# A change to a kernel

A Trainium2 kernel in Tile for eight cores. Each change is traced through the code before it is run; then its result is given, and at the end why.

## The inputs

From the reference program:

~~~python
D_MODEL = 1024
BATCH = 1
SEQ = 512
DEPTH = 1
RET_HEADS = 4
RET_DK = 128
RET_DV = D_MODEL // RET_HEADS
GDN_HEADS = 4
GDN_DK = 128
GDN_DV = D_MODEL // GDN_HEADS
CHUNK = 64
CONV_K = 4
N_GROUPS = 4
EXPERTS_PER_GROUP = 4
TOP_K = 2
D_FF_EXPERT = 512
ROPE_BASE = 10000.0
NORM_EPS = 1e-6
L2_EPS = 1e-6
N_MOD = 6
RET_QK = RET_HEADS * RET_DK
RET_V = RET_HEADS * RET_DV
GDN_QK = GDN_HEADS * GDN_DK
GDN_V = GDN_HEADS * GDN_DV
IN_WIDTHS = (RET_QK, RET_QK, RET_V, RET_V, GDN_QK, GDN_QK, GDN_V, GDN_V, GDN_HEADS, GDN_HEADS, D_MODEL, D_MODEL)
D_IN = sum(IN_WIDTHS)
F32 = jnp.float32
kernel_name = 'hybrid_retention_gdn_hmoe_block'
_drawn_inputs = setup_float32
def setup_float32(seed: int = 0) -> dict:
    key = jax.random.key(0)
    ks = jax.random.split(key, 20)
    L, G, E, F = DEPTH, N_GROUPS, EXPERTS_PER_GROUP, D_FF_EXPERT
    def nrm(k, shape, scale):
        return jax.random.normal(k, shape, F32) * scale
    dt = jnp.exp(jax.random.uniform(ks[8], (L, GDN_HEADS), F32, math.log(1e-3), math.log(1e-1)))
    return {
        'x': nrm(ks[0], (BATCH, SEQ, D_MODEL), 1.0),
        'c': nrm(ks[1], (BATCH, D_MODEL), 1.0),
        'mod_w': nrm(ks[2], (L, D_MODEL, N_MOD * D_MODEL), 0.5 * D_MODEL ** -0.5),
        'mod_b': nrm(ks[3], (L, N_MOD * D_MODEL), 0.02),
        'norm_mix_w': 1.0 + nrm(ks[4], (L, D_MODEL), 0.02),
        'w_in': nrm(ks[5], (L, D_MODEL, D_IN), D_MODEL ** -0.5),
        'gdn_conv_w': nrm(ks[6], (L, CONV_K, 2 * GDN_QK + GDN_V), CONV_K ** -0.5),
        'gdn_a_log': jnp.log(jax.random.uniform(ks[7], (L, GDN_HEADS), F32, 1.0, 16.0)),
        'gdn_dt_bias': dt + jnp.log(-jnp.expm1(-dt)),
        'gdn_norm_w': 1.0 + nrm(ks[9], (L, GDN_DV), 0.02),
        'w_out': nrm(ks[10], (L, D_MODEL, D_MODEL), D_MODEL ** -0.5),
        'norm_ffn_w': 1.0 + nrm(ks[11], (L, D_MODEL), 0.02),
        'w_group': nrm(ks[12], (L, D_MODEL, G), D_MODEL ** -0.5),
        'b_group': nrm(ks[13], (L, G), 0.01),
        'w_router': nrm(ks[14], (L, D_MODEL, G * E), D_MODEL ** -0.5),
        'b_router': nrm(ks[15], (L, G, E), 0.01),
        'w_gate': nrm(ks[16], (L, G, E, D_MODEL, F), D_MODEL ** -0.5),
        'w_up': nrm(ks[17], (L, G, E, D_MODEL, F), D_MODEL ** -0.5),
        'w_down': nrm(ks[18], (L, G, E, F, D_MODEL), F ** -0.5),
        'norm_out_w': 1.0 + nrm(ks[19], (D_MODEL,), 0.02),
    }
def setup_float32(seed=0):
    import zlib
    import numpy as np
    out = dict(_drawn_inputs(seed))
    spreads = {}
    factors = {'mod_b': 2.874,
     'norm_mix_w': 6.74,
     'gdn_norm_w': 8.0,
     'norm_ffn_w': 5.133,
     'b_group': 8.0,
     'b_router': 56.727,
     'norm_out_w': 7.823}
    for name, (base, spread) in spreads.items():
        noise = np.random.default_rng([zlib.crc32(name.encode()), seed]).standard_normal(out[name].shape)
        drawn = base * np.exp(spread * noise) if base else spread * noise
        out[name] = jnp.asarray(drawn.astype(out[name].dtype))
    for name, factor in factors.items():
        out[name] = (out[name] * factor).astype(out[name].dtype)
    return out
def setup_inputs():
    return {k: jnp.asarray(v).astype(jnp.bfloat16) for k, v in setup_float32(0).items()}
~~~

## The kernel

This version passes the check below. Parts that the changes do not touch are left out, as marked.

~~~python
import ml_dtypes
import numpy as np
import concourse.tile as tile
from concourse import mybir, bass
from concourse.kernels.custom_comms.mesh import (
    tile_mesh_allgather_device,
    tile_mesh_alltoall_device,
)
BF = mybir.dt.bfloat16
F32 = mybir.dt.float32
F16 = mybir.dt.float16
AF = mybir.ActivationFunctionType
ALU = mybir.AluOpType
AX = mybir.AxisListType
G8 = [list(range(8))]
T, D, DT = 512, 1024, 8
EPS = 1e-6
RS = 2.0 ** -6
NEG = -1e30
LN10 = float(np.log(1024.0))
OFF = dict(rq=0, rk=512, rv=1024, rg=2048, gq=3072, gk=3584, gv=4096, gz=5120, ga=6144, gb=6148, gta=6152, gtb=7176)
def input_shard_spec():
    c = ("core_a", "core_b", "hbm")
    return {
        "c": (None, c),
        "mod_w": (None, c, None),
        "w_gate": (None, None, None, None, None),
    }
def _tables():
    k = np.arange(128)
    perm = np.zeros((128, 128))
    perm[(k + 64) % 128, k] = 1.0
    i, j = k[None, :], k[:, None]
    bd = ((i // 16) == (j // 16)).astype(np.float64)
    half = 64
    invf = (1.0 / (np.float32(10000.0) ** (np.arange(half, dtype=np.float32) / np.float32(half)))).astype(np.float32)
    ang = (np.arange(T, dtype=np.float32)[:, None] * invf[None, :]).astype(np.float32).astype(np.float64)
    cos = np.tile(np.cos(ang).T, (2, 1))
    sin = np.concatenate([-np.sin(ang).T, np.sin(ang).T], 0)
    x = np.arange(T)[None, :]
    dm = []
    for h in range(4):
# ... lines 43 to 45 left out
    t["f16"] = np.concatenate([np.eye(128), perm, bd, 1.0 - bd, np.tile(1.0 + k[None, :], (128, 1))], 1).astype(np.float16)
# ... lines 47 to 56 left out
def kernel(tc, ins, outs):
    nc = tc.nc
    SP = nc.sync
    tabs = {n: nc.inline_tensor(a, name="tab_" + n) for n, a in _tables().items()}
    cm = tc.tile_pool(name="const", bufs=1)
    cp = cm.__enter__()
    ent = [cm]
    def pool(name, bufs=1, space=None):
        kw = {} if space is None else dict(space=space)
        m = tc.tile_pool(name=name, bufs=bufs, **kw)
        p = m.__enter__()
        ent.append(m)
        return p
    p1m = tc.tile_pool(name="ph1", bufs=1)
    p1 = p1m.__enter__()
    p0m = tc.tile_pool(name="ph0", bufs=1)
# ... lines 73 to 75 left out
    def tl(shape, dt, name):
        return cur[0].tile(shape, dt, name=name)
    PP = pool("psp", 2, bass.MemoryType.PSUM)
    PG = pool("psg", 4, bass.MemoryType.PSUM)
    PS = pool("pss", 2, bass.MemoryType.PSUM)
    def mm(out, lhsT, rhs, start=True, stop=True):
        return nc.tensor.matmul(out, lhsT, rhs, start=start, stop=stop)
    def pp0():
        return PP.tile([128, 512], F32, name="pp")
    def pg0():
        return PG.tile([128, 512], F32, name="pg")
    def psm0():
        return PS.tile([128, 512], F32, name="pss")
    alc = [pp0, pg0, psm0]
    def pp():
        return alc[0]()
    def pg():
        return alc[1]()
    def psm():
        return alc[2]()
    ET = mybir.EngineType
    def warm(n, w=512):
        p = psm()
        for i in range(n):
            mm(p[:, 0:w], wz[:, 0:128], wz[:].unsqueeze(1).to_broadcast([128, w // 128, 128]))
    order = tc.manual_schedule(engines={ET.Activation, ET.SP, ET.PE, ET.DVE})
    order.__enter__()
# ... lines 103 to 105 left out
    xs = p0.tile([128, 4, D], BF, name="xs")
# ... lines 107 to 111 left out
    nc.gpsimd.dma_start(out=c16[:, 0:128], in_=tabs["f16"][:, 0:128])
    id16, perm, bd1, nbd1, iota = (c16[:, q * 128:(q + 1) * 128] for q in range(5))
    mw = p1.tile([128, 6144], BF, name="mw")
    SP.dma_start(out=mw[:, 0:2048], in_=ins["mod_w"][0, :, 0:2048])
# ... lines 116 to 128 left out
    W = {}
    def wload(n, perv):
        t = pw_[0].tile([128, DT, 128], BF, name="w_" + n)
        off = (pid * 128 + OFF[n]) if perv else (hid * 128 + OFF[n])
        SP.dma_start(out=t[:], in_=ins["w_in"][0, :, bass.ds(SP.snap(off), 128)].rearrange("(a p) c -> p a c", p=128))
        W[n] = t
    wload("gk", False)
    wab = tl([128, DT, 8], BF, "wab")
    SP.dma_start(out=wab[:], in_=ins["w_in"][0, :, 6144:6152].rearrange("(a p) c -> p a c", p=128))
    dtb = tl([128, 8], BF, "dtb")
    nc.gpsimd.memset(dtb[:], 0.0)
    nc.gpsimd.dma_start(out=dtb[:, 0:4], in_=ins["gdn_dt_bias"][0:1, :].to_broadcast([128, 4]))
    alg = tl([128, 4], BF, "alg")
    nc.gpsimd.dma_start(out=alg[:], in_=ins["gdn_a_log"][0:1, :].to_broadcast([128, 4]))
    ohh = tl([128, 4], F32, "ohh")
    SP.dma_start(out=ohh[:], in_=tabs["oh"][bass.ds(hid, 1), :].to_broadcast([128, 4]))
    cw = ins["gdn_conv_w"]
    crow = tl([12, 128], BF, "crow")
    for i, off in ((0, hid * 128), (1, hid * 128 + 512), (2, pid * 128 + 1024)):
        SP.dma_start(out=crow[4 * i:4 * i + 4, :], in_=cw[0, :, bass.ds(SP.snap(off), 128)])
    wload("gq", False)
    wload("gv", True)
    c32 = tl([128, 384], F32, "c32")
    SP.dma_start(out=c32[:], in_=tabs["f32"][:, :])
    id32, triu, pairm = (c32[:, q * 128:(q + 1) * 128] for q in range(3))
    wload("gz", True)
    wload("gtb", True)
    epst = tl([128, 1], F32, "epst")
    nc.vector.memset(epst[:], EPS)
# ... lines 158 to 164 left out
    e0 = tl([128, 1], F32, "e0")
    nc.vector.tensor_scalar(e0[:], ccol[:], -80.0, None, op0=ALU.max)
    nc.scalar.activation(e0[:], e0[:], AF.Exp, scale=-1.0)
    nc.vector.tensor_scalar(e0[:], e0[:], 1.0, None, op0=ALU.add)
    nc.vector.reciprocal(e0[:], e0[:])
    sc = tl([128, 1], F16, "sc")
    nc.vector.tensor_mul(sc[:], e0[:], ccol[:])
    def modsend(lo, n, nm):
        pm = psm()
        for q in range(n):
            mm(pm[:, q:q + 1], mw[:, (lo + q) * 128:(lo + q + 1) * 128], sc[:])
        part = cp.tile([128, n], F32, name="mp" + nm)
        nc.scalar.activation(part[:], pm[:, 0:n], AF.Copy)
        allp = cp.tile([128, 8, n], F32, name="ma" + nm)
        tile_mesh_allgather_device(tc, allp[:], part[:], "R p f -> S p R f", replica_groups=G8)
        return allp
    def modrecv(allp, lo, n, nm):
        m = cp.tile([128, n], F32, name="mod" + nm)
        nc.vector.tensor_reduce(out=m[:], in_=allp[:].rearrange("p r f -> p f r"), axis=AX.X, op=ALU.add)
        nc.vector.tensor_add(m[:], m[:], vcol[:, lo:lo + n])
        return m
    cur[0] = p1
    ss = tl([128, 4], F32, "ss")
    sqj = p0.tile([128, D], BF, name="sqj")
    sqk = p0.tile([128, D], BF, name="sqk")
    xh = p0.tile([128, 4, D], F16, name="xh")
    rstd = tl([128, 4], F32, "rstd")
    ssx = tl([128, 2], F32, "ssx")
    def ssq3():
        nc.scalar.activation(sqj[:, 0:512], xs[:, 3, 0:512], AF.Square, accum_out=ssx[:, 0:1])
        nc.vector.scalar_tensor_tensor(sqk[:, 0:512], xs[:, 3, 512:1024], 1.0, xs[:, 3, 512:1024], op0=ALU.mult, op1=ALU.mult, accum_out=ssx[:, 1:2])
        nc.vector.tensor_add(ss[:, 3:4], ssx[:, 0:1], ssx[:, 1:2])
    def ssq(i):
        if i % 2 == 0:
            nc.scalar.activation(sqj[:], xs[:, i, :], AF.Square, accum_out=ss[:, i:i + 1])
        else:
            nc.vector.scalar_tensor_tensor(sqk[:], xs[:, i, :], 1.0, xs[:, i, :], op0=ALU.mult, op1=ALU.mult, accum_out=ss[:, i:i + 1])
    def xnorm(i):
        nc.scalar.activation(rstd[:, i:i + 2], ss[:, i:i + 2], AF.Ln, scale=1.0 / D, bias=epst[:])
        nc.scalar.activation(rstd[:, i:i + 2], rstd[:, i:i + 2], AF.Exp, scale=-0.5)
        for u in (i, i + 1):
            nc.vector.tensor_scalar(xh[:, u, :], xs[:, u, :], rstd[:, u:u + 1], None, op0=ALU.mult)
    warm(10)
    ssq(0)
    mra = modsend(0, 16, "a")
# ... lines 210 to 212 left out
    ssq3()
    warm(18)
    nc.scalar.activation(rstd[:, 2:4], ss[:, 2:4], AF.Ln, scale=1.0 / D, bias=epst[:])
    nc.scalar.activation(rstd[:, 2:4], rstd[:, 2:4], AF.Exp, scale=-0.5)
    m1 = cp.tile([128, 16], F32, name="moda")
    nc.vector.tensor_reduce(out=m1[:], in_=mra[:].rearrange("p r f -> p f r"), axis=AX.X, op=ALU.add)
    for u in (2, 3):
        nc.vector.tensor_scalar(xh[:, u, :], xs[:, u, :], rstd[:, u:u + 1], None, op0=ALU.mult)
    pv = psm()
    pvb = pv[:].bitcast(BF)
    nc.tensor.transpose(pvb[:, 0:73], vrow[0:73, :], idbf[0:73, 0:73])
    vcol = cp.tile([128, 73], F32, name="vcol")
    nc.scalar.activation(vcol[:], pvb[:, 0:73], AF.Copy)
    gnw = vcol[:, 72:73]
    vNO = cp.tile([128, 4, 64, 2], BF, name="vNO")
    nc.gpsimd.tensor_copy(vNO[:], vcol[:, 64:72].rearrange("p (h q) -> p q h", q=4).unsqueeze(2).to_broadcast([128, 4, 64, 2]))
    nc.vector.tensor_add(m1[:], m1[:], vcol[:, 0:16])
    amod = tl([128, 8], F32, "amod")
    nc.vector.scalar_tensor_tensor(amod[:], m1[:, 8:16], 1.0, vcol[:, 48:56], op0=ALU.add, op1=ALU.mult)
    xmT = tl([128, DT, T], F16, "xmT")
    for d2 in range(4):
        px = pg()
# ... lines 235 to 238 left out
        for q in range(2):
            d = 2 * d2 + q
            if d % 2 == 0 or d == 7:
                nc.vector.tensor_scalar(xmT[:, d, :], pxv[:, q * 512:(q + 1) * 512], amod[:, d:d + 1], m1[:, d:d + 1], op0=ALU.mult, op1=ALU.add)
            else:
                nc.scalar.activation(xmT[:, d, :], pxv[:, q * 512:(q + 1) * 512], AF.Identity, scale=amod[:, d:d + 1], bias=m1[:, d:d + 1])
    p0m.__exit__(None, None, None)
    p3m = tc.tile_pool(name="ph3", bufs=1)
    pw_[0] = p3m.__enter__()
    cur[0] = cp
    wload("rk", False)
    wload("rq", False)
    rope = cp.tile([128, 2, 512], F16, name="rope")
    SP.dma_start(out=rope[:], in_=tabs["rope"][:, :].rearrange("p (a t) -> p a t", a=2))
    cos, sin = rope[:, 0, :], rope[:, 1, :]
    wload("rg", True)
    wload("gta", True)
    wload("rv", True)
    dmh = tl([128, T], F16, "dmh")
    SP.dma_start(out=dmh[:], in_=tabs["dm"][bass.ds(SP.snap(hid * 128), 128), :])
# ... lines 259 to 261 left out
    SP.dma_start(out=xo[:], in_=ins["x"][0, bass.ds(SP.snap(pid * 64), 64), :])
    wo = tl([128, DT, D], BF, "wo")
    for q in range(4):
        SP.dma_start(out=wo[:, 2 * q:2 * q + 2, :], in_=ins["w_out"][0, q * 256:(q + 1) * 256, :].rearrange("(a p) c -> p a c", p=128))
    wrb = tl([128, DT, 20], BF, "wrb")
    SP.dma_start(out=wrb[:, :, 0:4], in_=ins["w_group"][0].rearrange("(a p) c -> p a c", p=128))
    SP.dma_start(out=wrb[:, :, 4:20], in_=ins["w_router"][0].rearrange("(a p) c -> p a c", p=128))
    brb = tl([64, 20], BF, "brb")
    SP.dma_start(out=brb[:, 0:4], in_=ins["b_group"][0:1, :].to_broadcast([64, 4]))
    SP.dma_start(out=brb[:, 4:20], in_=ins["b_router"][0].rearrange("g e -> (g e)").unsqueeze(0).to_broadcast([64, 16]))
    wg, wu, wd = [], [], []
    for e in range(2):
        ge, ee = SP.snap(hid), SP.snap(jid * 2 + e)
        for lst, nm in ((wg, "w_gate"), (wu, "w_up")):
            t = tl([128, DT, 512], BF, f"{nm}{e}")
            for q in range(4):
                SP.dma_start(out=t[:, 2 * q:2 * q + 2, :], in_=ins[nm][0, bass.ds(ge, 1), bass.ds(ee, 1), q * 256:(q + 1) * 256, :].rearrange("g e (a p) f -> p (g e a) f", p=128))
# ... lines 279 to 286 left out
    def mkdiag(a):
        for i in range(4):
            nc.vector.tensor_scalar(diag[:, a, i, :], id16[:], ccv[:, a * 4 + i:a * 4 + i + 1], None, op0=ALU.mult)
    def projh(n, p, hf):
        for k in range(4 * hf, 4 * hf + 4):
            mm(p[:], W[n][:, k, :], xmT[:, k, :], start=(k == 0), stop=(k == DT - 1))
    def projT(n):
        p = pp()
        projh(n, p, 0)
        projh(n, p, 1)
        return p
# ... lines 298 to 302 left out
    def conv(a, n):
        cpz = pp()
        for i in range(4):
            mm(cpz[:], diag[:, a, i, :], raws[n][:, 1 + i:1 + i + T], start=(i == 0), stop=(i == 3))
        return cpz
# ... lines 308 to 311 left out
    for n in range(4):
        for k in range(DT):
            mm(pab[:, n * 8:(n + 1) * 8], xmT[:, k, n * 128:(n + 1) * 128], wab[:, k, :], start=(k == 0), stop=(k == DT - 1))
    xab = tl([128, 4, 8], F32, "xab")
    nc.vector.tensor_tensor(xab[:], pab[:, 0:32].rearrange("p (n e) -> p n e", e=8), dtb[:].unsqueeze(1).to_broadcast([128, 4, 8]), op=ALU.add)
    nc.vector.tensor_tensor(xab[:], xab[:], sg8[:].unsqueeze(1).to_broadcast([128, 4, 8]), op=ALU.mult)
    xabs = tl([128, 4, 8], F32, "xabs")
    nc.vector.scalar_tensor_tensor(xabs[:], xab[:], -1.0, xab[:], op0=ALU.mult, op1=ALU.max)
# ... lines 320 to 326 left out
    nc.vector.tensor_mul(ea[:], ea[:], ohh[:])
    nc.vector.tensor_scalar(ea[:], ea[:], -1.0, None, op0=ALU.mult)
    nohh = tl([128, 4], F32, "nohh")
    nc.vector.tensor_scalar(nohh[:], ohh[:], -1.0, None, op0=ALU.mult)
    sp = tl([128, 4, 8], F32, "sp")
    spa = tl([128, 4, 8], F32, "spa")
    ld = tl([128, 4], F32, "ld")
    lb = tl([128, 4], F32, "lb")
    nc.vector.scalar_tensor_tensor(sp[:], xab[:], 0.0, lnl[:], op0=ALU.max, op1=ALU.add)
    nc.vector.tensor_tensor(spa[:, :, 0:4], sp[:, :, 0:4], ea[:].unsqueeze(1).to_broadcast([128, 4, 4]), op=ALU.mult)
    nc.vector.tensor_reduce(out=ld[:], in_=spa[:, :, 0:4], axis=AX.X, op=ALU.add)
    nc.vector.tensor_tensor(spa[:, :, 4:8], sp[:, :, 4:8], nohh[:].unsqueeze(1).to_broadcast([128, 4, 4]), op=ALU.mult)
    nc.vector.tensor_reduce(out=lb[:], in_=spa[:, :, 4:8], axis=AX.X, op=ALU.add)
    nc.vector.tensor_copy(raws["gq"][:, 4:], p[:])
    pgc = psm()
# ... lines 342 to 351 left out
    cK = tl([128, 4], F32, "cK")
    nc.vector.tensor_scalar(cK[:], g[:, 0:4], -1.0, None, op0=ALU.mult)
    nc.vector.tensor_sub(cols[:, 1, :], g[:, 4:8], g[:, 0:4])
    nc.vector.tensor_copy(cols[:, 2, :], lb[:])
# ... lines 356 to 367 left out
    for n in range(4):
        s = slice(n * 128, (n + 1) * 128)
        mm(pRA[:, s], cols[:, 0, n:n + 1].to_broadcast([128, 128]), id32[:], True, False)
        mm(pRA[:, s], idbf[:], mst[:], False, True)
    pqs = pg()
    mm(pqs[:], onesb[:], qsq[:])
# ... lines 374 to 388 left out
    U = tl([128, T], F16, "U")
# ... lines 390 to 394 left out
    for n in range(4):
        s = slice(n * 128, (n + 1) * 128)
        mm(pRQ2[:, s], g[:, n:n + 1].to_broadcast([128, 128]), id32[:], True, False)
        mm(pRQ2[:, s], idbf[:], mca[:], False, True)
    pt = pg()
    ptv = pt[:].bitcast(F16)
# ... lines 401 to 403 left out
    r4 = lambda t: t.rearrange("p (n t) -> p n t", n=4)
    b4 = lambda t: t.unsqueeze(1).to_broadcast([128, 4, 128])
    Ub = tl([128, T], F16, "Ub")
    nc.vector.tensor_tensor(r4(Ub[:]), r4(U[:]), b4(bd1), op=ALU.mult)
# ... lines 408 to 416 left out
    def bc4(col):
        return col.unsqueeze(2).to_broadcast([128, 4, 128])
    id4 = b4(id16)
    def prod(l, r):
        p = pg()
        for n in range(4):
            s = slice(n * 128, (n + 1) * 128)
            mm(p[:, s], l[:, s], r[:, s])
        return p
    def ev(p, name, eng):
        t = tl([128, T], F16, name)
        if eng == "a":
            nc.scalar.activation(t[:], p[:], AF.Copy)
        else:
            nc.vector.tensor_copy(t[:], p[:])
        return t
    def evadd(p, o, name):
        t = tl([128, T], F16, name)
        nc.vector.tensor_tensor(t[:], p[:], o[:], op=ALU.add)
        return t
    IU = tl([128, T], F16, "IU")
    nc.gpsimd.tensor_tensor(r4(IU[:]), r4(Ub[:]), id4, op=ALU.add)
    eI = tl([128, 4, 128], F16, "eI")
    nc.gpsimd.tensor_tensor(eI[:], id4, bc4(ecol[:, 3, :]), op=ALU.mult)
    ro = {}
    fs = {}
    def f_rope(n, hf):
        if hf == 0:
            fs[n] = pp()
        projh(n, fs[n], hf)
        if hf == 1:
            r = tl([128, T], F16, "rr")
            nc.scalar.activation(r[:], fs[n][:], AF.Copy, scale=1.0 if n == "rk" else 128.0 ** -0.5 * RS)
            fs[n + "r"] = r
    def f_rope2(n):
        r = fs[n + "r"]
        p2 = pp()
        mm(p2[:], perm[:], r[:])
        t1 = tl([128, T], F16, "t1")
        nc.vector.tensor_mul(t1[:], r[:], cos[:])
        t2 = tl([128, T], F16, "t2")
        nc.vector.tensor_tensor(t2[:], p2[:], sin[:], op=ALU.mult)
        o = tl([128, T], F16, "ro" + n)
        nc.vector.tensor_add(o[:], t1[:], t2[:])
        ro[n] = o
    rv = tl([128, 4, 128], F16, "rv")
    def f_rv(hf):
        if hf == 0:
            fs["rv"] = pp()
        pv2 = fs["rv"]
        for i in (2 * hf, 2 * hf + 1):
            for k in range(DT):
                mm(pv2[:, i * 128:(i + 1) * 128], xmT[:, k, i * 128:(i + 1) * 128], W["rv"][:, k, :], start=(k == 0), stop=(k == DT - 1))
        if hf == 1:
            nc.scalar.activation(rv[:], pv2[:].rearrange("p (n t) -> p n t", n=4), AF.Copy)
    sd = []
    def f_score(J):
        w = T - 128 * J
        ps = pp()
        mm(ps[:, 0:w], ro["rk"][:, J * 128:(J + 1) * 128], ro["rq"][:, J * 128:])
        t = tl([128, w], F16, f"sd{J}")
        nc.vector.tensor_tensor(t[:], ps[:, 0:w], dmh[:, 0:w], op=ALU.mult)
        sd.append(t)
    def f_por():
        por = psm()
        for J in range(4):
            mm(por[:, J * 128:], rv[:, J, :], sd[J][:], start=(J == 0), stop=(J == 3))
        fs["por"] = por
    def f_gate(n, nm, hf):
# ... lines 486 to 488 left out
        if hf == 1:
# ... lines 490 to 493 left out
            else:
                nc.scalar.activation(z[:], fs[n][:], AF.Tanh, scale=0.5)
                gg = tl([128, T], F16, "gg" + nm)
                nc.vector.scalar_tensor_tensor(gg[:], z[:], 1.0, fs["z" + nm][:], op0=ALU.add, op1=ALU.mult)
                fs["gg" + nm] = gg
    pays, recs = {}, {}
    def stats(p, nm):
        pay = tl([128, 8, 96], F32, "pay" + nm)
        pays[nm] = pay
        sq = ksq if nm == "B" else qsq
        nc.scalar.activation(sq[:], p[:], AF.Square)
        pq = pg()
        mm(pq[:], onesb[:], sq[:])
        return pq
    def stats2(pq, nm):
        nc.scalar.activation(pays[nm][:, :, 32:96], pq[:].rearrange("p (s t) -> p s t", s=8), AF.Copy)
    def send(p, gg, scal, nm):
        nc.vector.scalar_tensor_tensor(pays[nm][:].bitcast(F16)[:, :, 0:64], p[:].rearrange("p (s t) -> p s t", s=8), scal, gg[:].rearrange("p (s t) -> p s t", s=8), op0=ALU.mult, op1=ALU.mult)
        rec = cp.tile([128, 8, 96], F32, name="rec" + nm)
        tile_mesh_alltoall_device(tc, rec[:], pays[nm][:], replica_groups=G8)
        return rec
    def f_set6():
        nc.scalar.preload_act_table_set("natural_log_exp_and_others")
    def f_mod():
        fs["mrb"] = modsend(16, 32, "b")
# ... lines 519 to 529 left out
    def fill(n=1):
        for _ in range(n):
            if fills:
                fills.pop(0)()
# ... lines 534 to 536 left out
    for n in range(4):
        mm(pRQ[:, n * 128:(n + 1) * 128], g[:, n:n + 1].to_broadcast([128, 128]), id32[:])
    eq = tl([128, T], F16, "eq")
    nc.scalar.activation(eq[:], pRQ[:], AF.Exp)
# ... lines 541 to 563 left out
    XDT = evadd(prod(V8, P2T), P2T, "XDT")
# ... lines 565 to 570 left out
    YT = ev(prod(Wf, XDT), "YT", "v")
    Y = ev(pY, "Y", "a")
    nc.vector.tensor_tensor(kv[:, :, 0:128], ktm, bc4(ecol[:, 0, :]), op=ALU.mult)
    IYT = tl([128, T], F16, "IYT")
    nc.gpsimd.tensor_tensor(r4(IYT[:]), r4(YT[:]), id4, op=ALU.add)
    fill()
    pY2 = prod(YT, Y)
# ... lines 578 to 585 left out
    Z = tl([128, 4, 256], F16, "Z")
# ... lines 587 to 592 left out
    QT = evadd(prod(Y4, Q1T), Q1T, "QT")
    fill()
    WU = tl([128, 4, 256], F16, "WU")
# ... lines 596 to 611 left out
    S = tl([128, 4, 128], F16, "S")
# ... lines 613 to 618 left out
    MT = tl([128, 4, 128], F16, "MT")
    nc.vector.scalar_tensor_tensor(MT[:, 1:3, :], pM[:, 128:384].rearrange("p (n t) -> p n t", n=2), -1.0, eI[:, 1:3, :], op0=ALU.mult, op1=ALU.add)
    qg = tl([128, T], F16, "qg")
    nc.vector.tensor_mul(qg[:], qh[:], eq[:])
# ... lines 623 to 628 left out
    for n in (2, 3):
        pS = pg()
        mm(pS[:, 0:128], kg[:, n - 1, :], WU[:, n - 1, 128:256], True, False)
        mm(pS[:, 0:128], MT[:, n - 1, :], S[:, n - 1, :], False, True)
        nc.vector.tensor_copy(S[:, n, :], pS[:, 0:128])
        if n == 2:
# ... lines 635 to 638 left out
    for n in (1, 2, 3):
        s = slice(n * 128, (n + 1) * 128)
        mm(pvn[:, s], QT[:, s], Z[:, n, 128:256], True, False)
        mm(pvn[:, s], wTn[:, s], S[:, n, :], False, True)
    nc.vector.tensor_copy(vn[:, 1:4, :], pvn[:, 128:512].rearrange("p (n t) -> p n t", n=3))
    fill()
    po = pg()
    for n in range(4):
        s = slice(n * 128, (n + 1) * 128)
        v = WU[:, 0, 128:256] if n == 0 else vn[:, n, :]
        if n > 0:
            mm(po[:, s], S[:, n, :], qg[:, s], True, False)
        mm(po[:, s], v, qk[:, s], n == 0, True)
    def rfac1(rec, nm):
        sv = rec[:, :, 32:96].rearrange("p (h j) t -> p h j t", j=2)
        r = cp.tile([128, 4, 64], F32, name="rf" + nm)
        nc.vector.tensor_tensor(r[:], sv[:, :, 0, :], sv[:, :, 1, :], op=ALU.add)
        return r
    rhs_ = {}
    def rfac2(r, eps, sc2, nm):
        epr = cp.tile([128, 1], F32, name="epr" + nm)
        nc.gpsimd.memset(epr[:], 256.0 * eps * sc2)
        nc.scalar.activation(r[:], r[:], AF.Ln, scale=sc2, bias=epr[:])
        rh = cp.tile([128, 4, 64], F16, name="rh" + nm)
        nc.scalar.activation(rh[:], r[:], AF.Exp, scale=-0.5)
        rhs_[nm] = rh
    def rfac3(rec, nm):
        m = cp.tile([128, 8, 64], F16, name="mf" + nm)
        nc.vector.tensor_tensor(m[:].rearrange("p (h j) t -> p h j t", j=2), rec[:].bitcast(F16)[:, :, 0:64].rearrange("p (h j) t -> p h j t", j=2), rhs_[nm][:].unsqueeze(2).to_broadcast([128, 4, 2, 64]), op=ALU.mult)
        return m
    nwh = tl([128, 1], F32, "nwh")
    nc.vector.tensor_scalar(nwh[:], gnw[:], 8.0, None, op0=ALU.mult)
    pqB = stats(po, "B")
    fill()
    stats2(pqB, "B")
    recB = send(po, fs["ggB"], nwh[:], "B")
    while len(fills) > 3:
        fill()
    f_set6()
    fill()
    rB = rfac1(recB, "B")
    rfac2(rB, EPS * 128.0, 1.0, "B")
    fill()
    mB = rfac3(recB, "B")
    fill()
    pqA = stats(fs["por"], "A")
    stats2(pqA, "A")
    recA = send(fs["por"], fs["ggA"], 8.0 / 512, "A")
    cur[0] = cp
    u01 = tl([128, 128], BF, "u01")
    nc.vector.tensor_scalar(u01[:], mst, 0.0, None, op0=ALU.is_ge)
    pxo = psm()
    pxob = pxo[:].bitcast(BF)
    for d in range(DT):
        nc.tensor.transpose(pxob[:, d * 64:(d + 1) * 64], xo[:, d * 128:(d + 1) * 128], idbf[0:64, 0:64])
    xoT = tl([128, 8, 64], BF, "xoT")
    nc.vector.tensor_copy(xoT[:], pxob[:, 0:512].rearrange("p (d t) -> p d t", d=8))
    wr = tl([128, DT, 20], F32, "wr")
    nc.vector.tensor_copy(wr[:], wrb[:])
    m2 = modrecv(fs["mrb"], 16, 32, "b")
    af = tl([128, 8], F32, "af")
    nc.vector.scalar_tensor_tensor(af[:], m2[:, 16:24], 1.0, vcol[:, 56:64], op0=ALU.add, op1=ALU.mult)
    waf = tl([128, DT, 20], F32, "waf")
    nc.vector.tensor_tensor(waf[:], wr[:], af[:].unsqueeze(2).to_broadcast([128, 8, 20]), op=ALU.mult)
    gfh = tl([128, 8], F16, "gfh")
    nc.vector.tensor_copy(gfh[:], m2[:, 24:32])
    phh = [pp(), pp()]
    for d in range(DT):
        for r in range(8):
            mm(phh[d // 4][:, (d % 4) * 64:(d % 4 + 1) * 64], wo[:, r, d * 128:(d + 1) * 128], mB[:, r, :], start=(d % 4 == 0 and r == 0), stop=False)
    rA = rfac1(recA, "A")
    rfac2(rA, EPS * RS * RS, 2.0 ** -18, "A")
    pbr = psm()
    for d in range(DT):
        mm(pbr[0:64, 0:20], m2[:, 8 + d:9 + d].to_broadcast([128, 64]), wr[:, d, :], start=(d == 0), stop=(d == DT - 1))
    pgf = []
    for q in range(2):
        p = pg()
        pgf.append(p)
        for d in range(4):
            mm(p[:, d * 128:(d + 1) * 128], gfh[:, 4 * q + d:4 * q + d + 1].to_broadcast([128, 128]), id16)
    pNO = pg()
    for q in range(4):
        mm(pNO[:, q * 128:(q + 1) * 128], vNO[:, q, :, :].rearrange("p t h -> p (t h)"), idbf)
    mA = rfac3(recA, "A")
    GFr = tl([128, D], F16, "GFr")
    NO = tl([128, 512], F32, "NO")
    for q in range(2):
        nc.scalar.activation(GFr[:, q * 512:(q + 1) * 512], pgf[q][:], AF.Copy)
    nc.scalar.activation(NO[:], pNO[:], AF.Copy)
    brs = tl([64, 20], F32, "brs")
    nc.vector.tensor_tensor(brs[:], pbr[0:64, 0:20], brb[:], op=ALU.add)
    p3m.__exit__(None, None, None)
    p1m.__exit__(None, None, None)
    p2m = tc.tile_pool(name="ph2", bufs=1)
    cur[0] = p2m.__enter__()
    ent.append(p2m)
    for e in range(2):
        ge, ee = SP.snap(hid), SP.snap(jid * 2 + e)
        t = tl([128, 4, D], BF, f"wd{e}")
        for q in range(2):
            SP.dma_start(out=t[:, 2 * q:2 * q + 2, :], in_=ins["w_down"][0, bass.ds(ge, 1), bass.ds(ee, 1), q * 256:(q + 1) * 256, :].rearrange("g e (a p) f -> p (g e a) f", p=128))
        wd.append(t)
    hT = cp.tile([128, 8, 64], F32, name="hT")
    hsq = tl([128, 8, 64], BF, "hsq")
    phs = psm()
    pl = pg()
    for q in range(2):
        for d in range(4 * q, 4 * q + 4):
            for r in range(8):
                mm(phh[q][:, (d % 4) * 64:(d % 4 + 1) * 64], wo[:, r, d * 128:(d + 1) * 128], mA[:, r, :], start=False, stop=(d % 4 == 3 and r == 7))
        for d in range(4 * q, 4 * q + 4):
            nc.vector.scalar_tensor_tensor(hT[:, d, :], phh[q][:, (d % 4) * 64:(d % 4 + 1) * 64], m2[:, d:d + 1], xoT[:, d, :], op0=ALU.mult, op1=ALU.add)
            if d % 2 == 1:
                nc.scalar.activation(hsq[:, d - 1:d + 1, :], hT[:, d - 1:d + 1, :], AF.Square)
    for d in range(DT):
        mm(phs[:, 0:64], onesb[:], hsq[:, d, :], start=(d == 0), stop=(d == DT - 1))
    for d in range(DT):
        mm(pl[0:64, 0:20], hT[:, d, :], waf[:, d, :], start=(d == 0), stop=(d == DT - 1))
    psc = psm()
    for d in range(DT):
        mm(psc[0:64, 0:1], hsq[:, d, :], onesb[:, 0:1], start=(d == 0), stop=(d == DT - 1))
    hr = tl([128, 64], F32, "hr")
    hrh = tl([128, 64], F16, "hrh")
    nc.scalar.activation(hr[:], phs[:, 0:64], AF.Ln, scale=1.0 / D, bias=epst[:])
    nc.scalar.activation(hrh[:], hr[:], AF.Exp, scale=-0.5)
    hc = tl([64, 1], F32, "hc")
    nc.scalar.activation(hc[:], psc[0:64, 0:1], AF.Ln, scale=1.0 / D, bias=epst[0:64, :])
    nc.scalar.activation(hc[:], hc[:], AF.Exp, scale=-0.5)
    hA = tl([128, 8, 64], F16, "hA")
    nc.vector.tensor_tensor(hA[:], hT[:], af[:].unsqueeze(2).to_broadcast([128, 8, 64]), op=ALU.mult)
    hv = tl([128, 4, 64, 2], F16, "hv")
    for h in range(2):
        nc.gpsimd.tensor_copy(hv[:, :, :, h], hT[:, 4 * h:4 * h + 4, :])
    xfb = [tl([128, 4, 64], BF, f"xfb{q}") for q in range(2)]
    xfa = [tl([128, 4, 8, 64], BF, f"xfa{q}") for q in range(2)]
    def xhalf(q):
        sl = slice(4 * q, 4 * q + 4)
        nc.vector.tensor_tensor(hA[:, sl, :], hA[:, sl, :], hrh[:].unsqueeze(1).to_broadcast([128, 4, 64]), op=ALU.mult)
        sf = m2[:, 8 + 4 * q:12 + 4 * q]
        nc.vector.tensor_tensor(xfb[q][:].rearrange("p d (b a) -> p d a b", b=4), hA[:, sl, :].rearrange("p d (a b) -> p d a b", b=4), sf.unsqueeze(2).unsqueeze(3).to_broadcast([128, 4, 16, 4]), op=ALU.add)
        tile_mesh_allgather_device(tc, xfa[q][:], xfb[q][:], "R p d t -> S p d R t", replica_groups=G8)
    xhalf(0)
    lg = tl([64, 20], F32, "lg")
    nc.vector.scalar_tensor_tensor(lg[:], pl[0:64, 0:20], hc[:], brs[:], op0=ALU.mult, op1=ALU.add)
    gm = tl([64, 1], F32, "gm")
    nc.vector.tensor_reduce(out=gm[:], in_=lg[:, 0:4], axis=AX.X, op=ALU.max)
    og = tl([64, 4], F32, "og")
    nc.vector.tensor_scalar(og[:], lg[:, 0:4], gm[:], 1e30, op0=ALU.is_lt, op1=ALU.mult)
    ml = tl([64, 4, 4], F32, "ml")
    nc.vector.tensor_tensor(ml[:], lg[:, 4:20].rearrange("p (g e) -> p g e", g=4), og[:].unsqueeze(2).to_broadcast([64, 4, 4]), op=ALU.subtract)
    mlf = ml[:].rearrange("p g e -> p (g e)")
    m8 = tl([64, 8], F32, "m8")
    nc.vector.max(m8[:], mlf)
    nm1 = tl([64, 1], F32, "nm1")
    nc.vector.tensor_scalar(nm1[:], m8[:, 0:1], -1.0, None, op0=ALU.mult)
    ngm = tl([64, 1], F32, "ngm")
    nc.vector.tensor_scalar(ngm[:], gm[:], -1.0, None, op0=ALU.mult)
    ex = tl([64, 16], F32, "ex")
    nc.scalar.activation(ex[:], mlf, AF.Exp, bias=nm1[:])
    eg = tl([64, 4], F32, "eg")
    gs = tl([64, 1], F32, "gs")
    nc.scalar.activation(eg[:], lg[:, 0:4], AF.Exp, bias=ngm[:], accum_out=gs[:])
    nc.scalar.preload_act_table_set("silu_and_others")
    xhalf(1)
    den = tl([64, 1], F32, "den")
    cmb = tl([64, 16], F32, "cmb")
    nc.vector.scalar_tensor_tensor(cmb[:], mlf, m8[:, 1:2], ex[:], op0=ALU.is_ge, op1=ALU.mult, accum_out=den[:])
    nc.vector.tensor_mul(den[:], den[:], gs[:])
    nc.vector.reciprocal(den[:], den[:])
    cmbb = tl([64, 16], BF, "cmbb")
    nc.vector.tensor_scalar(cmbb[:], cmb[:], den[:], None, op0=ALU.mult)
    py = pg()
    for q in range(4):
        mm(py[:, q * 128:(q + 1) * 128], hv[:, q, :, :].rearrange("p t h -> p (t h)"), id16, start=(q == 0), stop=False)
    warm(5)
    xtok = tl([128, 4, D], BF, "xtok")
    def xtrans(q, h):
        p = pg() if h else pp()
        pb = p[:].bitcast(BF)
        for u in range(2):
            n = 2 * h + u
            for d in range(4):
                nc.tensor.transpose(pb[:, (4 * u + d) * 128:(4 * u + d + 1) * 128], xfa[q][:, d, 2 * n:2 * n + 2, :].rearrange("p r t -> p (r t)"), idbf)
        o, i = xtok[:, 2 * h:2 * h + 2, q * 512:(q + 1) * 512], pb[:, 0:1024].rearrange("p (u c) -> p u c", u=2)
        if h:
            nc.vector.tensor_copy(o, i)
        else:
            nc.scalar.activation(o, i, AF.Copy)
    pct = psm()
    mm(pct[0:16, 0:64], cmbb[:], cbf[0:64, 384:448])
    cpay = tl([16, 64], BF, "cpay")
    nc.vector.tensor_copy(cpay[:], pct[0:16, 0:64])
    crec = tl([2, 8, 64], BF, "crec")
    tile_mesh_alltoall_device(tc, crec[:], cpay[:], "R (S e) t -> S e R t", replica_groups=G8)
    xtrans(0, 0)
    xtrans(0, 1)
    warm(4)
    xtrans(1, 0)
    pcc = psm()
    pccb = pcc[:].bitcast(BF)
    for n in range(4):
        nc.tensor.transpose(pccb[:, 2 * n:2 * n + 2], crec[:, 2 * n:2 * n + 2, :].rearrange("e r t -> e (r t)"), idbf[0:2, 0:2])
    Mk = tl([128, 8], BF, "Mk")
    nc.vector.tensor_scalar(Mk[:], pccb[:, 0:8], 0.0, None, op0=ALU.is_gt)
    xtrans(1, 1)
    ppos = psm()
    mm(ppos[:, 0:8], u01[:], Mk[:], True, False)
    for n in range(3):
        mm(ppos[:, 2 * n + 2:8], onesb[:], Mk[:, 2 * n:2 * n + 2].unsqueeze(1).to_broadcast([128, 3 - n, 2]), False, n == 2)
    for n in range(4):
        mm(ppos[:, 8:10], onesb[:], Mk[:, 2 * n:2 * n + 2], n == 0, n == 3)
    posm = tl([128, 8], F32, "posm")
    nc.vector.scalar_tensor_tensor(posm[:], ppos[:, 0:8], 1.0, Mk[:], op0=ALU.add, op1=ALU.mult)
    posk = tl([128, 8], F32, "posk")
    ccol2 = tl([128, 8], F32, "ccol2")
    cmx = tl([1, 1], F32, "cmx")
    cnt = tl([1, 1], mybir.dt.int32, "cnt")
    Sel = tl([128, 4, 256], BF, "Sel")
    SelW = tl([128, 4, 256], BF, "SelW")
    SelWT = tl([128, 3, 4, 8, 16], BF, "SelWT")
    xg = tl([128, DT, 256], BF, "xg")
    sgt = tl([128, 2, 512], BF, "sgt")
    actt = tl([128, 2, 512], BF, "actt")
    yy = tl([128, 3, D], BF, "yy")
    yb = tl([128, 8, 512], BF, "yb")
    def sel(out, pos, C, w):
        for n in range(4):
            for e in range(2):
                j = 2 * n + e
                o, i, sc1 = out[:, n, e * C:(e + 1) * C], iota[:, 0:C], pos[:, j:j + 1]
                if w:
                    nc.vector.tensor_scalar(o, i, sc1, ccol2[:, j:j + 1], op0=ALU.is_equal, op1=ALU.mult)
                else:
                    nc.vector.tensor_scalar(o, i, sc1, None, op0=ALU.is_equal)
    def gather(C, Sel):
        nk = 512 // (2 * C)
        for k2 in range(DT // nk):
            p = pg() if k2 % 2 else pp()
            for q in range(nk):
                k = nk * k2 + q
                for n in range(4):
                    mm(p[:, q * 2 * C:(q + 1) * 2 * C], xtok[:, n, k * 128:(k + 1) * 128], Sel[:, n, 0:2 * C], start=(n == 0), stop=(n == 3))
            v = p[:].rearrange("p (q c) -> p q c", q=nk)
            h = nk // 2
            k = nk * k2
            nc.scalar.activation(xg[:, k:k + h, 0:2 * C], v[:, 0:h, :], AF.Copy)
            nc.vector.tensor_copy(xg[:, k + h:k + nk, 0:2 * C], v[:, h:nk, :])
    def gateup(p, w, e, C, o):
        for f in range(4):
            for k in range(DT):
                mm(p[:, o + f * C:o + (f + 1) * C], w[e][:, k, f * 128:(f + 1) * 128], xg[:, k, e * C:(e + 1) * C], start=(k == 0), stop=(k == DT - 1))
    def selT(s3, src):
        p = psm()
        pb = p[:].bitcast(BF)
        for n in range(4):
            nc.tensor.transpose(pb[:, n * 128:(n + 1) * 128], src[:, n, :], idbf)
        nc.scalar.activation(SelWT[:, s3].rearrange("c v r a -> c r v a"), pb[:, 0:512].rearrange("c (r v a) -> c r v a", r=8, v=4), AF.Copy)
    def act_(j, pgt, put, n=512):
        nc.scalar.activation(sgt[:, j, 0:n], pgt[:, 0:n], AF.Silu)
        nc.vector.tensor_tensor(actt[:, j, 0:n], put[:, 0:n], sgt[:, j, 0:n], op=ALU.mult)
    def scats(terms, first):
        for b in range(4):
            for hf in range(2):
                p = pp() if hf else pg()
                for i, e in enumerate(terms):
                    mm(p[:], SelWT[:, e, b].rearrange("c r a -> c (r a)"), yy[:, e, hf * 512:(hf + 1) * 512], start=(i == 0), stop=(i == len(terms) - 1))
                o = yb[:, b * 2 + hf, :]
                if not first:
                    nc.vector.tensor_tensor(o, p[:], o, op=ALU.add)
                elif hf:
                    nc.scalar.activation(o, p[:], AF.Copy)
                else:
                    nc.vector.tensor_copy(o, p[:])
    SelR = tl([128, 4, 128], BF, "SelR")
    SelWR = tl([128, 4, 128], BF, "SelWR")
    def rsel(c0):
        nc.vector.tensor_scalar(posk[:], posm[:], -float(c0), None, op0=ALU.add)
        sel(SelR, posk, 64, False)
        sel(SelWR, posk, 64, True)
    def rest():
        gather(64, SelR)
        for e in range(2):
            pgt, put = pp(), pg()
            gateup(pgt, wg, e, 64, 0)
            gateup(put, wu, e, 64, 0)
            act_(e, pgt, put, 256)
        selT(2, SelWR[:])
        for hf in range(2):
            p = pp() if hf else pg()
            for e in range(2):
                for f in range(4):
                    mm(p[e * 64:(e + 1) * 64, :], actt[:, e, f * 64:(f + 1) * 64], wd[e][:, f, hf * 512:(hf + 1) * 512], start=(f == 0), stop=(f == 3))
            nc.vector.tensor_tensor(yy[:, 2, hf * 512:(hf + 1) * 512], p[:], GFr[:, hf * 512:(hf + 1) * 512], op=ALU.mult)
    sel(Sel, posm, 128, False)
    gather(128, Sel)
    nc.vector.tensor_reduce(out=cmx[:], in_=ppos[0:1, 8:10], axis=AX.X, op=ALU.max)
    nc.vector.tensor_copy(cnt[:], cmx[:])
    nc.vector.tensor_copy(ccol2[:], pccb[:, 0:8])
    sel(SelW, posm, 128, True)
    for e in range(2):
        pgt, put = pp(), pg()
        gateup(pgt, wg, e, 128, 0)
        gateup(put, wu, e, 128, 0)
        act_(e, pgt, put)
        if e == 0:
            rsel(128)
            nmax = nc.values_load(cnt[0:1, 0:1], min_val=0, max_val=512)
            tc.mark_branch_hint_location("ovf", hint="LikelyTaken")
    for e in range(2):
        selT(e, SelW[:, :, e * 128:(e + 1) * 128])
    for e in range(2):
        for hf in range(2):
            p = pp() if hf else pg()
            for f in range(4):
                mm(p[:], actt[:, e, f * 128:(f + 1) * 128], wd[e][:, f, hf * 512:(hf + 1) * 512], start=(f == 0), stop=(f == 3))
            nc.vector.tensor_tensor(yy[:, e, hf * 512:(hf + 1) * 512], p[:], GFr[:, hf * 512:(hf + 1) * 512], op=ALU.mult)
    ct = [0, 0, 0]
    def rot(i):
        ct[i] += 1
        return bk[i][ct[i] % 2]
    bk = [[pp0(), pp0()], [pg0(), pg0()], [psm0(), psm0()]]
    alc[:] = [lambda: rot(0), lambda: rot(1), lambda: rot(2)]
    with tc.If(nmax > 128, label="ovf", preferred_fallthrough_block=False) as cmp:
        rest()
        scats((0, 1, 2), True)
        with tc.If(nmax > 192):
            for c0 in (192, 256, 320, 384, 448):
                rsel(c0)
                rest()
                scats((2,), False)
    with cmp.Else():
        scats((0, 1), True)
    alc[:] = [pp0, pg0, psm0]
    nc.scalar.preload_act_table_set("natural_log_exp_and_others")
    ov = outs[0][0].rearrange("s d -> (s d)").rearrange("(r p f) -> p r f", r=8, f=512)
    yr = [tl([128, 8, 256], BF, f"yr{q}") for q in range(2)]
    for q in range(2):
        tile_mesh_alltoall_device(tc, yr[q][:], yb[:, :, q * 256:(q + 1) * 256], "R (S a) u c -> S (a u) R c", replica_groups=G8)
    ys = tl([128, 4, 512], BF, "ys")
    for q in range(2):
        sl = slice(q * 256, (q + 1) * 256)
        nc.vector.tensor_tensor(ys[:, :, sl], yr[q][:, 0:4, :], yr[q][:, 4:8, :], op=ALU.add)
        for r in range(4):
            mm(py[:, sl], idbf, ys[:, r, sl], start=False, stop=(q == 1 and r == 3))
    fsq = tl([128, 512], BF, "fsq")
    fs_ = tl([128, 1], F32, "fs")
    nc.scalar.activation(fsq[:], py[:], AF.Square, accum_out=fs_[:])
    pf = psm()
    mm(pf[:, 0:1], pairm[:], fs_[:])
    fr = tl([128, 1], F32, "fr")
    nc.scalar.activation(fr[:], pf[:, 0:1], AF.Ln, scale=1.0 / D, bias=epst[:])
    nc.scalar.activation(fr[:], fr[:], AF.Exp, scale=-0.5)
    oas = []
    for q in range(2):
        sl = slice(q * 256, (q + 1) * 256)
        fo = tl([128, 256], BF, f"fo{q}")
        nc.vector.scalar_tensor_tensor(fo[:], py[:, sl], fr[:], NO[:, sl], op0=ALU.mult, op1=ALU.mult)
        oa = tl([128, 8, 256], BF, f"oa{q}")
        tile_mesh_allgather_device(tc, oa[:], fo[:], "R p f -> S p R f", replica_groups=G8)
        oas.append(oa)
    for q in range(2):
        sl = slice(q * 256, (q + 1) * 256)
        SP.dma_start(out=ov[0:64, :, sl], in_=oas[q][0:64, :, :])
        nc.scalar.dma_start(out=ov[64:128, :, sl], in_=oas[q][64:128, :, :])
    order.__exit__(None, None, None)
    for m in reversed(ent):
        m.__exit__(None, None, None)
~~~

## The check

Each version is built for the chip and then run in the instruction-level simulator with its race detector on. The run must end, and the outputs must be finite and agree with the reference within bounds. A version can fail by a data race, a semaphore race, a deadlock, NaN or inf, wrong values, a read of memory that it has not written, or a refusal by the build. The simulator fills memory that was never written with NaN and refuses most reads of bytes that still belong to an earlier tile. Tile gives a tile its slot at its first write; tiles of one tag take their slots in the order in which the code first writes them, while other ready work may be reordered; a deadlock over slots is found when the kernel is built. The race detector takes semaphore waits and drains, with what follows from them, as order. Queue order serves between TensorE's matmuls and transposes, except in the row-tile case below; on another engine it does not order a compute instruction's write after an earlier compute instruction's read, whatever the distance. It also counts as data races, when nothing orders them, two engines on one PSUM bank and 32-partition quadrant, reads included; two matmuls from different row tiles of one tiling mode into one bank and quadrant; and two Pool instructions in which different Q7 cores both read or both write the same 16 partitions, the cores being counted from each operand's start partition. A wait on an engine's compute instruction covers its earlier compute instructions. Most reads of SBUF or PSUM bytes last written under another tensor's name are refused, padding included.

## Change 1, to the kernel above

~~~diff
--- before.py
+++ after.py
@@ -753,11 +753,11 @@
                 nc.scalar.activation(hsq[:, d - 1:d + 1, :], hT[:, d - 1:d + 1, :], AF.Square)
     for d in range(DT):
         mm(phs[:, 0:64], onesb[:], hsq[:, d, :], start=(d == 0), stop=(d == DT - 1))
-    for d in range(DT):
-        mm(pl[0:64, 0:20], hT[:, d, :], waf[:, d, :], start=(d == 0), stop=(d == DT - 1))
     psc = psm()
     for d in range(DT):
         mm(psc[0:64, 0:1], hsq[:, d, :], onesb[:, 0:1], start=(d == 0), stop=(d == DT - 1))
+    for d in range(DT):
+        mm(pl[0:64, 0:20], hT[:, d, :], waf[:, d, :], start=(d == 0), stop=(d == DT - 1))
     hr = tl([128, 64], F32, "hr")
     hrh = tl([128, 64], F16, "hrh")
     nc.scalar.activation(hr[:], phs[:, 0:64], AF.Ln, scale=1.0 / D, bias=epst[:])
@@ -804,16 +804,16 @@
     den = tl([64, 1], F32, "den")
     cmb = tl([64, 16], F32, "cmb")
     nc.vector.scalar_tensor_tensor(cmb[:], mlf, m8[:, 1:2], ex[:], op0=ALU.is_ge, op1=ALU.mult, accum_out=den[:])
-    nc.vector.tensor_mul(den[:], den[:], gs[:])
+    cmbb = tl([64, 16], BF, "cmbb")
+    nc.vector.reciprocal(gs[:], gs[:])
     nc.vector.reciprocal(den[:], den[:])
-    cmbb = tl([64, 16], BF, "cmbb")
-    nc.vector.tensor_scalar(cmbb[:], cmb[:], den[:], None, op0=ALU.mult)
+    nc.vector.tensor_scalar(cmbb[:], cmb[:], den[:], gs[:], op0=ALU.mult, op1=ALU.mult)
     py = pg()
     for q in range(4):
         mm(py[:, q * 128:(q + 1) * 128], hv[:, q, :, :].rearrange("p t h -> p (t h)"), id16, start=(q == 0), stop=False)
-    warm(5)
+    warm(6)
     xtok = tl([128, 4, D], BF, "xtok")
-    def xtrans(q, h):
+    def xtrans(q, h, act=False):
         p = pg() if h else pp()
         pb = p[:].bitcast(BF)
         for u in range(2):
@@ -821,7 +821,7 @@
             for d in range(4):
                 nc.tensor.transpose(pb[:, (4 * u + d) * 128:(4 * u + d + 1) * 128], xfa[q][:, d, 2 * n:2 * n + 2, :].rearrange("p r t -> p (r t)"), idbf)
         o, i = xtok[:, 2 * h:2 * h + 2, q * 512:(q + 1) * 512], pb[:, 0:1024].rearrange("p (u c) -> p u c", u=2)
-        if h:
+        if h and not act:
             nc.vector.tensor_copy(o, i)
         else:
             nc.scalar.activation(o, i, AF.Copy)
@@ -841,17 +841,21 @@
         nc.tensor.transpose(pccb[:, 2 * n:2 * n + 2], crec[:, 2 * n:2 * n + 2, :].rearrange("e r t -> e (r t)"), idbf[0:2, 0:2])
     Mk = tl([128, 8], BF, "Mk")
     nc.vector.tensor_scalar(Mk[:], pccb[:, 0:8], 0.0, None, op0=ALU.is_gt)
-    xtrans(1, 1)
+    ccol2 = tl([128, 8], F32, "ccol2")
+    nc.vector.tensor_copy(ccol2[:], pccb[:, 0:8])
     ppos = psm()
     mm(ppos[:, 0:8], u01[:], Mk[:], True, False)
     for n in range(3):
         mm(ppos[:, 2 * n + 2:8], onesb[:], Mk[:, 2 * n:2 * n + 2].unsqueeze(1).to_broadcast([128, 3 - n, 2]), False, n == 2)
     for n in range(4):
         mm(ppos[:, 8:10], onesb[:], Mk[:, 2 * n:2 * n + 2], n == 0, n == 3)
+    xtrans(1, 1, True)
+    warm(2)
     posm = tl([128, 8], F32, "posm")
+    posh = tl([128, 8], F16, "posh")
+    nc.vector.scalar_tensor_tensor(posh[:], ppos[:, 0:8], 1.0, Mk[:], op0=ALU.add, op1=ALU.mult)
     nc.vector.scalar_tensor_tensor(posm[:], ppos[:, 0:8], 1.0, Mk[:], op0=ALU.add, op1=ALU.mult)
     posk = tl([128, 8], F32, "posk")
-    ccol2 = tl([128, 8], F32, "ccol2")
     cmx = tl([1, 1], F32, "cmx")
     cnt = tl([1, 1], mybir.dt.int32, "cnt")
     Sel = tl([128, 4, 256], BF, "Sel")
@@ -930,11 +934,10 @@
                 for f in range(4):
                     mm(p[e * 64:(e + 1) * 64, :], actt[:, e, f * 64:(f + 1) * 64], wd[e][:, f, hf * 512:(hf + 1) * 512], start=(f == 0), stop=(f == 3))
             nc.vector.tensor_tensor(yy[:, 2, hf * 512:(hf + 1) * 512], p[:], GFr[:, hf * 512:(hf + 1) * 512], op=ALU.mult)
-    sel(Sel, posm, 128, False)
+    nc.vector.tensor_tensor(Sel[:].rearrange("p n (e c) -> p (n e) c", e=2), iota.unsqueeze(1).to_broadcast([128, 8, 128]), posh[:].unsqueeze(2).to_broadcast([128, 8, 128]), op=ALU.is_equal)
     gather(128, Sel)
     nc.vector.tensor_reduce(out=cmx[:], in_=ppos[0:1, 8:10], axis=AX.X, op=ALU.max)
     nc.vector.tensor_copy(cnt[:], cmx[:])
-    nc.vector.tensor_copy(ccol2[:], pccb[:, 0:8])
     sel(SelW, posm, 128, True)
     for e in range(2):
         pgt, put = pp(), pg()
@@ -974,7 +977,7 @@
     ov = outs[0][0].rearrange("s d -> (s d)").rearrange("(r p f) -> p r f", r=8, f=512)
     yr = [tl([128, 8, 256], BF, f"yr{q}") for q in range(2)]
     for q in range(2):
-        tile_mesh_alltoall_device(tc, yr[q][:], yb[:, :, q * 256:(q + 1) * 256], "R (S a) u c -> S (a u) R c", replica_groups=G8)
+        tile_mesh_alltoall_device(tc, yr[q][:], yb[:, :, q * 256:(q + 1) * 256], "R (S a) u c -> S (a u) R c", replica_groups=G8, stream=f"s{q}")
     ys = tl([128, 4, 512], BF, "ys")
     for q in range(2):
         sl = slice(q * 256, (q + 1) * 256)
@@ -995,7 +998,7 @@
         fo = tl([128, 256], BF, f"fo{q}")
         nc.vector.scalar_tensor_tensor(fo[:], py[:, sl], fr[:], NO[:, sl], op0=ALU.mult, op1=ALU.mult)
         oa = tl([128, 8, 256], BF, f"oa{q}")
-        tile_mesh_allgather_device(tc, oa[:], fo[:], "R p f -> S p R f", replica_groups=G8)
+        tile_mesh_allgather_device(tc, oa[:], fo[:], "R p f -> S p R f", replica_groups=G8, stream=f"s{q}")
         oas.append(oa)
     for q in range(2):
         sl = slice(q * 256, (q + 1) * 256)
~~~

### Trace

**Step 1. Hunks in order.**
- Hunk 1 moves the eight `pl` matmuls behind the eight `psc` matmuls. `pl` is tag `pg`, `psc` is tag `pss`.
- Hunk 2 takes reciprocals of `gs` and `den` separately and applies both in one `tensor_scalar` into `cmbb`. `warm(5)` becomes `warm(6)`, and `xtrans` gains `act`.
- Hunk 3 sends the copy of `xtrans` to ScalarE when `act` is set.
- Hunk 4 moves the `ccol2` copy up beside `Mk`, and moves `xtrans(1, 1, True)` after the `ppos` matmuls. It adds `warm(2)` (tag `pss`) and `posh` [128, 8] F16.
- Hunk 5 builds `Sel` with one `tensor_tensor` of `iota` against `posh`, and drops the late `ccol2` copy.
- Hunks 6 and 7 give the last two alltoalls and the last two allgathers `stream=f"s{q}"`.

**Step 2. Does the swap of `pl` and `psc` disturb slots or sums?** `pl = pg()` is still first written before `py`, the next `pg` tile in the code. The `pss` order is `pxo`, `pbr`, `phs`, `psc`. `psc` needs the slot of `pbr`, whose reader `brs` stands on VectorE before the `hT` operations, and that reader waits on no later `pl`. `pl`, `phs` and `psc` are separate tiles and so separate banks, and each chain has its own `start=(d == 0)`. The readers `hc` and `lg` follow the writes. `hsq` and `hT` are complete inputs in both orders, so the swap only changes PE order.

**Step 3. Is the routing weight still the same number?** Before, `den` became `1/(den*gs)`. Now `nc.vector.reciprocal(gs[:], gs[:])` and `reciprocal(den)` are followed by `cmb * den * gs`. `gs` comes from `accum_out=gs[:]` of the ScalarE exponential; it is a sum over four terms, one of which is exp(0) = 1, so it is at least 1. `den` holds the top term exp(0) = 1, so it is at least 1 also. No infinity arises. `gs` has no later reader that would want the uninverted value. Both pointer scalars are [64, 1] F32, which meets the rule in the Trainium skill's "VectorE: DVE Perf Modes" that two such scalars share a dtype. `accum_out` to `reciprocal` on VectorE is a read after write, which Tile tracks through tile accesses. `cmbb` is written before `mm(pct[0:16, 0:64], cmbb[:], ...)`.

**Step 4. The `pss` tag with two slots, by hand.** First writes from `phs` on: `phs` a, `psc` b, `warm(6)` a, `pct` b, `warm(4)` a, `pcc` b, `ppos` a, `warm(2)` b, `selT(0)` b, `selT(1)` a.
- `warm(6)` needs the end of `hr`'s read of `phs`, which is done on ScalarE earlier.
- `pcc` needs `pct` released: `cpay` on VectorE reads it, before the alltoall that feeds `pcc`.
- `ppos` needs only `warm(4)`, PE work itself.
- `warm(2)` needs `pcc` released. Its readers are `Mk` and the `ccol2` copy.

Would `warm(2)` block on a reader that itself waits behind PE work after `warm(2)`? Formerly the `ccol2` read stood after `gather`, which would have made a cycle. The new lines put `nc.vector.tensor_copy(ccol2[:], pccb[:, 0:8])` directly after `Mk`, and the late copy is deleted. On VectorE nothing between needs `warm(2)`, so the slot comes free.
- `selT(0)` takes the slot of `warm(2)`, PE work itself, and `selT(1)` that of `ppos`, once `ppos` is released. Its last reader is the `cmx` reduce, which follows `gather(128, Sel)`; `gather` uses only `pp` and `pg`. The reduce therefore runs before `selT` without waiting on it.
- The two `psm0()` tiles in `bk` come after `selT(1)` and find both slots released by ScalarE copies.

No cycle over slots appears.

**Step 5. The moved `xtrans(1, 1, True)`.** Its `pg` tile follows that of `xtrans(0, 1)`. With `pl`, `py`, and these two, four slots suffice, and `py` stays live as before. The copy is now `nc.scalar.activation(o, i, AF.Copy)`, reading bf16 from PSUM and writing BF in SBUF. ScalarE may read PSUM at any dtype. `xtok[:, 2:4, 512:1024]` is written before `gather` reads it. PE order is `ppos`, transposes, `warm(2)`, then `gather`. `ppos` waits on `Mk`, which needs only `crec`, so the transposes do not hold it back. On ScalarE the copy of `xtrans(1, 0)` precedes, and neither waits on later work.

**Step 6. `ppos` accumulation.** First group: start in `[0:8]`, three adds into `[2:8]`, `[4:8]`, `[6:8]`, with stop at n = 2. Then `[8:10]` starts and clears the bank's bits, after the first group has finished. The data stays, so `posh` and `posm` read correct sums, each with one PSUM input and one SBUF input `Mk`.

**Step 7. `posh` in F16 and the new `Sel`.** Positions run from 0 to at most 512, all integers that F16 holds exactly. `iota` comes from the f16 table, `1.0 + k` over 128 columns, 1 to 128. The output view `(n e) c` merges n stride 256 and e stride 128, giving eight rows of 128. Row j = 2n + e matches `pos[:, j]`, the index that `sel` used. First row j = 0: n 0, e 0, columns 0:128. Middle row j = 3: n 1, e 1, columns 128:256 of n = 1. Last row j = 7: n 3, e 1. All 1024 columns are written. Position 0 (unselected) matches no `iota` value, and positions above 128 match none either, as before. Shapes are [128, 8, 128] three times, F16 inputs in SBUF, both from partition 0. `iota` lies in `c16`, which `sel` still reads at this point for `SelW`, as it did for `Sel`.

**Step 8. `ccol2` readers.** `sel(SelW, posm, 128, True)` and `rsel` read it after the early write. The tile is named once now, in the `ph2` pool, and nothing writes it later. `posh` adds 32 bytes a partition, padding included.

**Step 9. The streams.** Do two streams let one collective overwrite another's data? `yr0` and `yr1` are distinct tiles, fed from disjoint columns of `yb`. `oa0` and `oa1` are distinct, fed from `fo0` and `fo1`. Every core issues the four in one program order, so the peers name the same stream for the same exchange. `s0` carries `yr0` and then `oa0`; `fo0` depends on `py` after both `yr` tiles have been received, so uses within a stream are ordered by data on the core itself. No crossbar transpose is in flight here. How the mesh helper assigns semaphores per stream does not appear, and the Trainium skill does not say; no printed line shows a conflict.

**Step 10. Forecast.** No printed line leads to a fault. The riskiest new access is `warm(2)` taking `pcc`'s bank, closed by the early `nc.vector.tensor_copy(ccol2[:], pccb[:, 0:8])`. Next is the F16 equality, closed by exact integers up to 512. Some doubt stays with the streams. The version is expected to pass.

Verdict before the run: it passes the check (chance of passing: 83 in 100).

### Result

The version passed the check.

## Why change 1 passed

A near version deadlocked:

~~~text
concourse.bass_interp.DeadlockException: Deadlock detected!
Tile pss_1388 (needed by I-1389, InstMatmult from kernel.py::82) is waiting for a slot of tag 'pss' (without tag= or offset=, a tile's tag is its name) of pool 'pss' (bufs=2); all of that tag's slots are held by pss_1362, pss_1369.
If the tiles on a line above must be live at the same time, raise bufs= for their tag or give some of them another tag.
Core 0, ins I-1390, InstMatmult from kernel.py::82 deadlocked waiting for instruction I-1389, InstMatmult from kernel.py::82 to start in instruction I-1390
[cut]
~~~

From that version to this one:

~~~diff
--- before.py
+++ after.py
@@ -806,5 +806,7 @@
     nc.vector.scalar_tensor_tensor(cmb[:], mlf, m8[:, 1:2], ex[:], op0=ALU.is_ge, op1=ALU.mult, accum_out=den[:])
     cmbb = tl([64, 16], BF, "cmbb")
-    nc.vector.tensor_scalar(cmbb[:], cmb[:], den[:], gs[:], op0=ALU.divide, op1=ALU.divide)
+    nc.vector.reciprocal(gs[:], gs[:])
+    nc.vector.reciprocal(den[:], den[:])
+    nc.vector.tensor_scalar(cmbb[:], cmb[:], den[:], gs[:], op0=ALU.mult, op1=ALU.mult)
     py = pg()
     for q in range(4):
@@ -840,4 +842,6 @@
     Mk = tl([128, 8], BF, "Mk")
     nc.vector.tensor_scalar(Mk[:], pccb[:, 0:8], 0.0, None, op0=ALU.is_gt)
+    ccol2 = tl([128, 8], F32, "ccol2")
+    nc.vector.tensor_copy(ccol2[:], pccb[:, 0:8])
     ppos = psm()
     mm(ppos[:, 0:8], u01[:], Mk[:], True, False)
@@ -853,5 +857,4 @@
     nc.vector.scalar_tensor_tensor(posm[:], ppos[:, 0:8], 1.0, Mk[:], op0=ALU.add, op1=ALU.mult)
     posk = tl([128, 8], F32, "posk")
-    ccol2 = tl([128, 8], F32, "ccol2")
     cmx = tl([1, 1], F32, "cmx")
     cnt = tl([1, 1], mybir.dt.int32, "cnt")
@@ -936,5 +939,4 @@
     nc.vector.tensor_reduce(out=cmx[:], in_=ppos[0:1, 8:10], axis=AX.X, op=ALU.max)
     nc.vector.tensor_copy(cnt[:], cmx[:])
-    nc.vector.tensor_copy(ccol2[:], pccb[:, 0:8])
     sel(SelW, posm, 128, True)
     for e in range(2):
~~~

The riskiest place is `warm(2)`. Tag `pss` has two slots, and the first writes run `pcc`, `ppos`, `warm(2)`, so `warm(2)` needs the slot of `pcc`. The engines named in `tc.manual_schedule`, PE and VectorE (`ET.DVE`) among them, keep the written order, and `warm(2)` stands before `gather` on PE.

`nc.vector.tensor_copy(ccol2[:], pccb[:, 0:8])` now directly follows `Mk`, so both readers of `pcc` finish without `gather`.

In the near version that copy stood after `gather(128, Sel)` on VectorE, behind the `xg` copies. Those need `gather`'s matmuls, which PE holds behind `warm(2)`, which waits for `pcc`: a cycle. The message says `pss_1388` is needed by I-1389 and both slots are held by `pss_1362` and `pss_1369`. Giving one number to each tile and each instruction in the written order fits exactly: `pcc` is 1362, its four transposes 1363 to 1366, `Mk` and its write 1367 and 1368, `ppos` 1369, its eight matmuls 1370 to 1377, the tile, eight transposes and copy of `xtrans(1, 1, True)` 1378 to 1387, and the tile of `warm(2)` 1388. I-1389 and I-1390 are then `warm(2)`'s two matmuls.

The deciding rule comes from the code (`bufs` of 2, the order) and the message. In the earlier passing kernel the late copy was harmless: no `warm(2)` stood there, and the next `pss` tile was `selT`'s, after `gather` on PE. Tile found the deadlock while building, so no program resulted.

The change of `divide` into reciprocals is not needed to explain the message; the divide form without the cycle is not run.

On a chip. No chip run of this version is shown, and a pass in the simulator leaves that open.

The trace in hindsight. Step 4 decided it: it ran the two slots by hand, found that the former late read "would have made a cycle", and closed it with the early copy. The near version's message bears this out. Step 9 rested on the unprinted mesh helper; the pass settles in the simulator that `stream=f"s{q}"` brings no reported race or deadlock there. The pass likewise settles the F16 equality of step 7 within the check's bounds.

To carry over. When a PSUM tile is added early on an in-order PE queue, list the readers of the tile whose slot it takes, and check that none sits on its engine behind work that needs PE instructions after the new tile.
